# A change to a kernel

A Trainium2 kernel in Tile for eight cores. Each change is traced through the code before it is run; then its result is given, and at the end why.

## The inputs

From the reference program:

~~~python
D_MODEL = 2048
BATCH = 1
SEQ = 512
DEPTH = 1
DIFF_HEADS = 4
DIFF_QK_DIM = 64
DIFF_V_DIM = 2 * DIFF_QK_DIM
DIFF_WIDTH = DIFF_HEADS * DIFF_V_DIM
DIFF_QK_COLS = DIFF_HEADS * 2 * DIFF_QK_DIM
SWA_Q_HEADS = 8
SWA_KV_HEADS = 2
SWA_GROUP = SWA_Q_HEADS // SWA_KV_HEADS
SWA_HEAD_DIM = 64
SWA_WINDOW = 128
SWA_WIDTH = SWA_Q_HEADS * SWA_HEAD_DIM
SWA_KV_COLS = SWA_KV_HEADS * SWA_HEAD_DIM
RWKV_HEADS = 16
RWKV_HEAD_DIM = 64
RWKV_WIDTH = RWKV_HEADS * RWKV_HEAD_DIM
DECAY_LORA = 96
ICLR_LORA = 96
GATE_LORA = 256
RWKV_COLS = 3 * RWKV_WIDTH + DECAY_LORA + ICLR_LORA + GATE_LORA
MIX_WIDTH = DIFF_WIDTH + SWA_WIDTH + RWKV_WIDTH
IN_COLS = 2 * DIFF_QK_COLS + DIFF_WIDTH + SWA_WIDTH + 2 * SWA_KV_COLS + RWKV_COLS
FFN_HIDDEN = (8 * D_MODEL + 3 * 256 - 1) // (3 * 256) * 256
ALIBI_HEADS = DIFF_HEADS + SWA_Q_HEADS
Q_BLOCK = 128
NORM_EPS = 1e-5
RWKV_GN_EPS = 64e-5
NEG_INF = -1e30
kernel_name = 'hybrid_diffattn_swa_sink_rwkv7_swiglu'
~~~

The reference program's inputs, by name, type and shape, before any split over the cores:

~~~text
x: bfloat16 [1, 512, 2048]
attn_norm_g: bfloat16 [1, 2048]
w_in: bfloat16 [1, 2048, 5824]
diff_lambda: bfloat16 [1, 4, 64]
diff_subln_g: bfloat16 [1, 128]
swa_sinks: bfloat16 [1, 8]
rwkv_mu: bfloat16 [1, 3520]
rwkv_w0: bfloat16 [1, 1024]
rwkv_w2: bfloat16 [1, 96, 1024]
rwkv_a0: bfloat16 [1, 1024]
rwkv_a2: bfloat16 [1, 96, 1024]
rwkv_g2: bfloat16 [1, 256, 1024]
rwkv_k_k: bfloat16 [1, 1024]
rwkv_k_a: bfloat16 [1, 1024]
rwkv_r_k: bfloat16 [1, 16, 64]
rwkv_ln_w: bfloat16 [1, 1024]
rwkv_ln_b: bfloat16 [1, 1024]
w_out: bfloat16 [1, 2048, 2048]
ffn_norm_g: bfloat16 [1, 2048]
w_gate_up: bfloat16 [1, 2048, 11264]
w_down: bfloat16 [1, 5632, 2048]
final_norm_g: bfloat16 [2048]
~~~

## The kernel

This version passes the check below. Parts that the changes do not touch are left out, as marked.

~~~python
import contextlib
import ml_dtypes
import numpy as np
import concourse.bass as bass
from concourse import mybir
BF = mybir.dt.bfloat16
F32 = mybir.dt.float32
ALU = mybir.AluOpType
ACT = mybir.ActivationFunctionType
AX = mybir.AxisListType
GROUP = [list(range(8))]
C0 = float(np.exp(-0.5))
RW0 = 2304
SYNC = mybir.DependencyInfo(mybir.DependencyClass.Sync, mybir.DependencyReason.DATA)
def input_shard_spec():
    eight = ("core_a", "core_b", "hbm")
    spec = {
        "w_out": (None, None, eight),
        "w_down": (None, eight, None),
        "rwkv_r_k": (None, eight, None),
        "swa_sinks": (None, eight),
        "ffn_norm_g": (None, eight),
# ... lines 23 to 27 left out
    return spec
def _constants():
    i = np.arange(128)
    j = np.arange(64)
# ... lines 32 to 34 left out
    ident = np.eye(128)
# ... lines 36 to 57 left out
    bias = np.zeros((8, 128, 2, 896), np.float32)
# ... lines 59 to 71 left out
    bias = bias.reshape(1024, 1792).astype(ml_dtypes.bfloat16)
    return pack, sel, samep, bias
def kernel(tc, ins, outs):
    nc = tc.nc
    pid = nc.partition_id()
# ... lines 77 to 82 left out
    v, s, g, te = nc.vector, nc.scalar, nc.gpsimd, nc.tensor
# ... lines 84 to 86 left out
    PS = st.enter_context(tc.psum_pool(name="PS", bufs=1))
    NB = {"u": 3, "f": 2, "t": 1, "l": 2}
    def bank(dt=F32, shape=(128, 512), tag="u"):
        return PS.tile(list(shape), dt, name="bank" + tag, tag="bank" + tag, bufs=NB[tag])
    flip = [0]
    def evac(out, in_):
        flip[0] ^= 1
        if flip[0]:
            v.tensor_copy(out, in_)
        else:
            s.copy(out, in_)
    def after(dma, trig):
        tc.add_manual_dep(dma.ins, trig.ins.name, SYNC, reason="turn on the DMA engines")
    def w0t(name, shape, dt=BF, **kw):
        return W0.tile(list(shape), dt, name=name, **kw)
    cb = w0t("cb", [128, 704 + 128])
    ident = cb[:, 0:128]
    same64 = cb[:, 128:256]
    id64 = cb[:, 256:320]
# ... lines 106 to 110 left out
    nc.scalar.dma_start(out=cb[:, 0:128], in_=cpk[:, 0:128])
    nc.scalar.dma_start(out=prowA[:], in_=ins["attn_norm_g"][0, :].rearrange("(a b) -> a b", a=16))
    pcm = w0t("pcm", [128, 4])
    def flat(name, off=0, n=128):
        return ins[name][:].flatten()[bass.ds(off, n)].rearrange("(p a) -> p a", a=1)
    v.memset(pcm[:], 0.0)
    nc.scalar.dma_start(out=pcm[0:56, 3:4], in_=flat("rwkv_mu", pid * 56 + 3072, 56))
    for n in (1, 0, 2):
        nc.scalar.dma_start(out=pcm[:, n : n + 1], in_=flat("rwkv_mu", pid * 128 + 1024 * n))
    nc.scalar.dma_start(out=cb[:, 128:768], in_=cpk[:, 128:768])
    xts = []
    for tb in range(4):
        nc.sync.dma_start(out=wd[:, tb, :], in_=x[0, tb * 128 : (tb + 1) * 128, :])
        xts.append(wd[:, tb, :])
    stP1 = contextlib.ExitStack()
    P1 = stP1.enter_context(tc.sbuf_pool(name="P1", bufs=1, side="right"))
    stP2 = contextlib.ExitStack()
    mixd = w0t("mixd", [128, 8, 256])
    mixs = w0t("mixs", [128, 4, 512])
    w_o = w0t("w_o", [128, 16, 256])
    xs = w0t("xs", [128, 4, 256])
    bias = w0t("bias", [128, 2, 896])
    rsb = w0t("rsb", [128, 512], F32)
    rs4 = w0t("rs4", [128, 4], F32)
    cf = w0t("cf", [128, 256], F32)
    samep, identf = cf[:, 0:128], cf[:, 128:256]
    onesf = w0t("onesf", [8, 1], F32)
    dc = w0t("dc", [128, 32], F32)
    pc = w0t("pc", [128, 32], F32)
    pcb = w0t("pcb", [128, 14])
    pcl = w0t("pcl", [128, 6])
    pcf = w0t("pcf", [128, 6], F32)
    mixr = w0t("mixr", [128, 8, 512], tag="wide")
    P2 = stP2.enter_context(tc.sbuf_pool(name="P2", bufs=1, side="left"))
    xT = [P1.tile([128, 4, 512], BF, name="xT%d" % i) for i in range(4)]
    def wtile(off, n):
        return w_in[0, :, bass.ds(off, n)].rearrange("(c p) n -> p c n", p=128)
    def wt(name):
        return P1.tile([128, 16, 128], BF, name=name)
    wsqk_t, wva_t, wdk_t, wdq_t = wt("wsqk_t"), wt("wva_t"), wt("wdk_t"), wt("wdq_t")
    wv_t, wr_t, wk_t, wl_t = wt("wv_t"), wt("wr_t"), wt("wk_t"), wt("wl_t")
    hd = pid // 2
    half = pid % 2
    kvh = pid // 4
    pc_late = [(4, "r_k"), (5, "ln_w"), (6, "ln_b")]
    for n, nm in ((2, "k_k"), (0, "w0"), (1, "a0"), (3, "k_a")):
        g.dma_start(out=pcb[:, 5 + n : 6 + n], in_=flat("rwkv_" + nm))
    v.memset(wl_t[:, :, 56:64], 0.0)
    nc.sync.dma_start(out=wl_t[:, :, 0:56], in_=wtile(RW0 + 3072 + pid * 56, 56))
    nc.sync.dma_start(out=wl_t[:, :, 64:128], in_=wtile(2176 + kvh * 64, 64))
    nc.sync.dma_start(out=wk_t[:], in_=wtile(RW0 + 1024 + pid * 128, 128))
    nc.sync.dma_start(out=wr_t[:], in_=wtile(RW0 + pid * 128, 128))
    nc.sync.dma_start(out=wv_t[:], in_=wtile(RW0 + 2048 + pid * 128, 128))
    nc.sync.dma_start(out=wdk_t[:], in_=wtile(512 + hd * 128, 128))
    snk = w0t("snk", [128, 1])
    lam4 = w0t("lam4", [128, 256])
    v.memset(dc[:, 19:20], -0.5)
    v.memset(dc[:, 20:28], -0.5)
    mhalf = dc[:, 19:20]
    mhalf8 = dc[:, 20:28]
    v.memset(onesf[:], 1.0)
    scanm = P2.tile([128, 512], BF, name="scanm")
    v.memset(scanm[:], 1.0)
    v.memset(scanm[:].rearrange("p (c t) -> p c t", t=64)[:, :, 0:1], 0.0)
    v.tensor_copy(identf, ident)
    pcA = w0t("pcA", [128, 16], F32)
    pst = bank(BF, (128, 1024))
    te.transpose(pst[:, 0:16], prowA[:], ident[0:16, 0:16])
    v.tensor_copy(pcA[:], pst[:, 0:16])
    def spread(out, col, n, m):
        ps = bank(tag="l")
        w = 128 // m
        for c in range(n):
            for j in range(m):
                te.matmul(ps[j * w : j * w + w, c * 128 : c * 128 + 128],
                          lhsT=col(c, j).to_broadcast([128, w]), rhs=identf, start=True, stop=True)
        if out is not None:
            v.tensor_copy(out, ps[:])
        return ps
    ss4 = w0t("ss4", [128, 4], F32)
    for tb in range(4):
        junk = P2.tile([128, 2048], BF, name="junk", tag="pT")
        for c4 in range(4):
            pt = bank(BF, (128, 4, 128), tag="u" if c4 % 2 else "f")
            for ci in range(4):
                c = c4 * 4 + ci
                te.transpose(pt[:, ci, :], xts[tb][:, c * 128 : (c + 1) * 128], ident)
            if c4 == 3 and tb % 2 == 0:
                for ci in range(4):
# ... lines 200 to 226 left out
    rk_c, lnw_c, lnb_c, g08 = [pcf[:, 2 + i : 3 + i] for i in range(4)]
    om = [dc[:, i : i + 1] for i in range(4)]
    w0h, a0h = dc[:, 4:5], dc[:, 5:6]
    c2, c1 = dc[:, 6:7], dc[:, 7:8]
    def proj(w, m, tag="f"):
        ps = bank(tag=tag)
        for c in range(16):
            te.matmul(ps[0:m, :], lhsT=w[:, c, 0:m], rhs=xT[c // 4][:, c % 4, :], start=(c == 0), stop=(c == 15))
        return ps
    tms = [P2.tile([128, 513], F32, name="tm%d" % i) for i in range(2)]
# ... lines 237 to 239 left out
    def shift(ps, m, i, out):
        tm = tms[turn[0] % 2]
        turn[0] += 1
        v.tensor_mul(tm[0:m, 1:513], ps[0:m, :], rsb[0:m, :])
        o = P2.tile([128, 512], F32, name="tmo", bufs=2)
        s.activation(o[0:m, :], tm[0:m, 1:513], ACT.Copy, scale=om[i][0:m, :])
        return v.scalar_tensor_tensor(out[0:m, :], tm[0:m, 0:512], mu[i][0:m, :], o[0:m, :], op0=ALU.mult, op1=ALU.add)
    lmine = P2.tile([56, 512], BF, name="lmine")
    psl = proj(wl_t, 128)
    lmi = shift(psl, 56, 3, lmine)
    with tc.issue_after(lmi.ins):
        v.tensor_copy(pc[:, 5:9], pcb[:, 5:9])
        v.tensor_scalar(dc[:, 4:6], pc[:, 5:7], 0.5, None, op0=ALU.mult)
        v.tensor_scalar(dc[:, 6:7], pc[:, 8:9], 0.5, None, op0=ALU.mult)
        v.tensor_scalar(dc[:, 7:8], pc[:, 8:9], -0.5, 1.0, op0=ALU.mult, op1=ALU.add)
    vbT = P2.tile([128, 512], BF, name="vbT")
    v.tensor_mul(vbT[64:128, :], psl[64:128, :], rsb[64:128, :])
    lall = w0t("lall", [128, 8, 512], tag="wide")[0:56]
    with tc.collective(replica_groups=GROUP, shared_outs=[lall], sems=1) as cc:
        inc = cc.remote_dma_broadcast_einops(lall, lmine[:], remote_sem=cc.sems[0], repeat="R p f -> S p R f")
        trig = cc.last_trigger
        cc.wait_inc(cc.sems[0], inc, acquire=[lall])
    lora_dst = {}
    for nm, n in (("w2", 2), ("a2", 3), ("g2", 5)):
        lora_dst[nm] = P2.tile([56, n, 128], BF, name=nm + "p")
        g.memset(lora_dst[nm][:], 0.0)
    def lora_rows(nm, slot0, first, count):
        done = 0
        while done < count:
            j = first + done
            slot, p = j // 56, j % 56
            n = min(56 - p, count - done)
            nc.sync.dma_start(
                out=lora_dst[nm][p : p + n, slot - slot0, :], in_=ins["rwkv_" + nm][0, done : done + n, :]
            )
            done += n
    lora_rows("w2", 0, 0, 96)
    lora_rows("a2", 1, 96, 96)
    for o, off, n in (
        (wdq_t[:], hd * 128, 128),
        (wva_t[:], 1024 + hd * 128, 128),
        (wsqk_t[:, :, 0:64], 1536 + pid * 64, 64),
        (wsqk_t[:, :, 64:128], 2048 + kvh * 64, 64),
    ):
        after(nc.sync.dma_start(out=o, in_=wtile(off, n)), trig)
    lora_rows("g2", 3, 192, 256)
    w2p, a2p, g2p = lora_dst["w2"], lora_dst["a2"], lora_dst["g2"]
    nc.sync.dma_start(out=bias[:], in_=cbi[bass.ds(pid * 128, 128), :].rearrange("p (a b) -> p a b", a=2))
    nc.sync.dma_start(out=snk[:], in_=ins["swa_sinks"][:, :].to_broadcast([128, 1]))
    nc.sync.dma_start(
        out=lam4[:], in_=ins["diff_lambda"][:].flatten().rearrange("(a b) -> a b", a=1).to_broadcast([128, 256])
    )
    def t512(name, dt=BF, tag=None):
        return P2.tile([128, 512], dt, name=name, tag=tag or name)
    kT = t512("kT")
    shift(proj(wk_t, 128), 128, 1, kT)
    ksq = t512("ksq")
    s.activation(ksq[:], kT[:], ACT.Square, scale=kk_c)
    pss = bank()
    for c in range(4):
        te.matmul(pss[:, c * 2 : c * 2 + 2], lhsT=ksq[:, c * 128 : c * 128 + 128],
                  rhs=same64.rearrange("p (h n) -> p h n", h=2)[:, :, 0], start=True, stop=True)
    kss = P2.tile([128, 16], F32, name="kss")
    v.tensor_scalar(kss[:, 0:8], pss[:, 0:8], 1e-24, None, op0=ALU.max)
    g.tensor_tensor(kss[:, 8:16], kss[:, 0:8], mhalf8, op=ALU.pow)
    rn = spread(None, lambda c, j: kss[:, 8 + 2 * c + j : 9 + 2 * c + j], 4, 2)
    kkn = t512("kkn")
    v.scalar_tensor_tensor(kkn[:], kT[:], kk_c, rn[:], op0=ALU.mult, op1=ALU.mult)
    rT = t512("rT")
    shift(proj(wr_t, 128), 128, 0, rT)
    tw = P2.tile([56, 2, 512], BF, name="tw")
    s.activation(tw[:], lall[:, 0:2, :], ACT.Tanh)
    last = [None]
    def lora(wp, src, n, s0):
        ps = bank()
        for i in range(n):
            last[0] = te.matmul(ps[:], lhsT=wp[:, i, :], rhs=src[:, s0 + i, :], start=(i == 0), stop=(i == n - 1))
        return ps
    thw = t512("thw")
    s.activation(thw[:], lora(w2p, tw, 2, 0)[:], ACT.Tanh, bias=w0h, scale=0.5)
    tha = t512("tha")
    psa = lora(a2p, lall, 3, 1)
    s.activation(tha[:], psa[:], ACT.Tanh, bias=a0h, scale=0.5)
    vT = t512("vT")
    with tc.issue_after(last[0].ins):
        shift(proj(wv_t, 128), 128, 2, vT)
    sig = t512("sig", F32)
    v.tensor_scalar(sig[:], thw[:], 0.5, 0.5, op0=ALU.mult, op1=ALU.add)
    cs = t512("cs", F32)
    v.tensor_tensor_scan(cs[:], scanm[:], sig[:], 0.0, op0=ALU.mult, op1=ALU.add)
    Ep = P2.tile([128, 8, 65], F32, name="Ep")
    g.memset(Ep[:, :, 0:1], 1.0)
    E3 = t512("E3", F32)
    c64 = lambda ap: ap.rearrange("p (c t) -> p c t", t=64)
    s.activation(Ep[:, :, 1:65], c64(cs[:]), ACT.Exp, scale=-C0)
    expi = s.activation(E3[:], cs[:], ACT.Exp, scale=C0)
    kTd = P2.tile([128, 512], BF, name="kTd")
    v.tensor_mul(kTd[:], proj(wdk_t, 128)[:], rsb[:])
    qT = P2.tile([128, 256], BF, name="qT")
    psq = bank(tag="f")
    for c in range(16):
        te.matmul(psq[:, 0:256], lhsT=wdq_t[:, c, :], rhs=xT[c // 4][:, c % 4, bass.ds(half * 256, 256)],
                  start=(c == 0), stop=(c == 15))
    v.scalar_tensor_tensor(
        qT[:], psq[:, 0:256], 0.125, rsb[:, bass.ds(half * 256, 256)], op0=ALU.mult, op1=ALU.mult
    )
    ah = t512("ah")
    s.activation(ah[:], tha[:], ACT.Copy, scale=0.5, bias=0.5)
    b2 = t512("b2")
    g.tensor_mul(b2[:], ah[:], kkn[:])
    km = t512("km")
    s.activation(km[:], tha[:], ACT.Identity, scale=c2, bias=c1)
    g.tensor_mul(km[:], km[:], kT[:])
    ar = P2.tile([128, 2, 512], BF, name="ar")
    v.scalar_tensor_tensor(c64(ar[:, 0, :]), c64(kkn[:]), -1.0, Ep[:, :, 0:64], op0=ALU.mult, op1=ALU.mult)
    bh, kh = t512("bh"), t512("kh")
    v.tensor_mul(bh[:], b2[:], E3[:])
    v.tensor_mul(c64(ar[:, 1, :]), c64(rT[:]), Ep[:, :, 1:65])
    khi = v.tensor_mul(kh[:], km[:], E3[:])
    heads = (slice(0, 64), slice(64, 128))
    bc8 = lambda ap: ap.unsqueeze(1).to_broadcast([128, 8, 64])
    def unit(name, n=64, tag=None):
        return P2.tile([128, 8, n], BF, name=name, tag=tag or name, bufs=8 if tag else 1)
    def grid(fn, tag="u"):
        ps = bank(F32, (128, 8, 64), tag)
        for h in heads:
            for c in range(8):
                fn(ps, h, c)
        return ps
    Ad, Nn = unit("Ad", tag="ut"), unit("Nn")
    psA = grid(
        lambda ps, h, c: te.matmul(
            ps[h, c, :], lhsT=ar[h, 0, c * 64 : c * 64 + 64], rhs=bh[h, c * 64 : c * 64 + 64], start=True, stop=True
        )
    )
    v.tensor_mul(Ad[:], psA[:], bc8(lo16))
    v.tensor_mul(Nn[:], psA[:], bc8(lon))
    MB, MK = unit("MB"), unit("MK", 128)
    def cross(lhs, dst, low=None):
        for c0 in (0, 4):
            ps = bank(F32, (128, 4, 128))
            for h in heads:
                for c in range(4):
                    t = slice((c0 + c) * 64, (c0 + c) * 64 + 64)
                    te.matmul(ps[h, c, :], lhsT=lhs[h, t], rhs=ar[h, :, t], start=True, stop=True)
            if low is not None:
                v.tensor_mul(low[:, c0 : c0 + 4, :], ps[:, :, 0:64], up16.unsqueeze(1).to_broadcast([128, 4, 64]))
                v.tensor_mul(dst[:, c0 : c0 + 4, :], ps[:, :, 64:128], up2[:, 64:128].unsqueeze(1).to_broadcast([128, 4, 64]))
                continue
            v.tensor_mul(dst[:, c0 : c0 + 4, :], ps[:], up2.unsqueeze(1).to_broadcast([128, 4, 128]))
    Ld, IL = unit("Ld", tag="ut"), unit("IL", tag="ut")
    cross(bh, MB, Ld)
    v.tensor_add(IL[:], Ld[:], bc8(id64))
    def step(name, l, r, add=None):
        out = unit(name, tag="ut")
        ps = grid(lambda ps, h, c: te.matmul(ps[h, c, :], lhsT=l[h, c, :], rhs=r[h, c, :], start=True, stop=True))
        if add is None:
            s.copy(out[:], ps[:])
        else:
            v.tensor_add(out[:], ps[:], add[:])
        return out
# ... lines 401 to 403 left out
    RHS = unit("RHS", 128)
    Vn, Bn, Kn = unit("Vn"), unit("Bn"), unit("Kn")
    for src, dst in ((ar[:, 0, :], RHS[:, :, 0:64]), (vT[:], Vn[:]), (bh[:], Bn[:]), (kh[:], Kn[:])):
        pt = bank(BF, (128, 8, 64))
        for h in heads:
            for c in range(8):
                te.transpose(pt[h, c, :], src[h, c * 64 : c * 64 + 64], ident[h, h])
        evac(dst, pt[:])
    A4 = step("A4", L2, A2)
    L4 = step("L4", A2, L2)
    Q1 = step("Q1", A2, IL, IL)
    psx = grid(lambda ps, h, c: te.matmul(ps[h, c, :], lhsT=MK[h, c, 0:64], rhs=Vn[h, c, :], start=True, stop=True))
    evac(RHS[:, :, 64:128], psx[:])
    A8 = step("A8", L4, A4)
    Q2 = step("Q2", A4, Q1, Q1)
    DT = step("DT", A8, Q2, Q2)
    BT = step("BT", Nn, DT)
    Bm = step("Bm", DT, Nn)
    def apply(name, l, r, add):
        out = unit(name, 128)
        for c0 in (0, 4):
            ps = bank(F32, (128, 4, 128))
            for h in heads:
                for c in range(4):
                    te.matmul(ps[h, c, :], lhsT=l[h, c0 + c, :], rhs=r[h, c0 + c, :], start=True, stop=True)
            if add is None:
                evac(out[:, c0 : c0 + 4, :], ps[:])
            else:
                v.tensor_add(out[:, c0 : c0 + 4, :], ps[:], add[:, c0 : c0 + 4, :])
        return out
    R1 = apply("R1", DT, RHS, None)
    B2T = step("B2T", Bm, BT)
    R2 = apply("R2", BT, R1, R1)
    GW = apply("GW", B2T, R2, R2)
    MT = unit("MT")
    psM = grid(lambda ps, h, c: te.matmul(ps[h, c, :], lhsT=GW[h, c, 0:64], rhs=Bn[h, c, :], start=True, stop=True))
    v.tensor_add(MT[:], psM[:], bc8(id64))
    def build(ps, h, c, pairs):
        for i, (l, r) in enumerate(pairs):
            te.matmul(ps[h, c, :], lhsT=l, rhs=r, start=(c == 0 and i == 0), stop=False, skip_group_check=True)
    pN = grid(
        lambda ps, h, c: build(ps, h, c, [(Bn[h, c, :], GW[h, c, 64:128]), (Kn[h, c, :], Vn[h, c, :])]), tag="l"
    )
    psH = grid(
        lambda ps, h, c: te.matmul(ps[h, c, :], lhsT=GW[h, c, 0:64], rhs=MB[h, c, :], start=True, stop=True)
    )
    HT = unit("HT")
    v.tensor_add(HT[:], psH[:], c64(ar[:, 1, :]))
    psY = grid(
        lambda ps, h, c: build(
            ps, h, c, [(MB[h, c, :], GW[h, c, 64:128]), (MK[h, c, 64:128], Vn[h, c, :])]
        ),
        tag="l",
    )
    with tc.issue_after(khi.ins):
        v.tensor_copy(pcf[:, 0:5], pcl[:, 0:5])
        v.tensor_scalar(pcf[:, 5:6], pcl[:, 5:6], 0.8, None, op0=ALU.mult)
    sg = P2.tile([56, 5, 512], BF, name="sg")
    with tc.issue_after(expi.ins):
        s.activation(sg[:], lall[:, 3:8, :], ACT.Tanh, scale=0.5)
    psg = bank()
    for i in range(5):
        te.matmul(psg[:, 0:1], lhsT=g2p[:, i, :], rhs=ones[0:56, 0:1], start=(i == 0), stop=(i == 4))
    gsum = P2.tile([128, 1], F32, name="gsum")
    v.tensor_scalar(gsum[:], psg[:, 0:1], 0.5, None, op0=ALU.mult)
    gT = t512("gT")
    s.activation(gT[:], lora(g2p, sg, 5, 0)[:], ACT.Identity, scale=0.5, bias=gsum[:])
    rk = t512("rk")
    g.tensor_mul(rk[:], rT[:], km[:])
    rksel = P2.tile([128, 128], BF, name="rksel")
    v.tensor_scalar(rksel[:], same64, rk_c, None, op0=ALU.mult)
    psb = bank()
    te.matmul(psb[:], lhsT=rksel[:], rhs=rk[:], start=True, stop=True)
    bon = t512("bon")
    v.tensor_mul(bon[:], psb[:], vT[:])
    v.tensor_scalar(bon[:], bon[:], lnb_c, None, op0=ALU.add)
    ymix = t512("ymix")
    yn = unit("yn")
    bst = P2.tile([128, 8, 6], F32, name="bst")
    bag = P2.tile([128, 8, 2], F32, name="bag")
    brs = P2.tile([128, 8], F32, name="brs")
    S = None
    for c in range(8):
        if c:
            for h in heads:
                te.matmul(psY[h, c, :], lhsT=HT[h, c, :], rhs=S[h, :], start=False, stop=True, skip_group_check=True)
        if c < 7:
            if c:
                for h in heads:
                    te.matmul(
                        pN[h, c, :], lhsT=MT[h, c, :], rhs=S[h, :], start=False, stop=True, skip_group_check=True
                    )
            S = P2.tile([128, 64], BF, name="S%d" % c)
            s.activation(S[:], pN[:, c, :], ACT.Copy, scale=Ep[:, c, 64:65])
        v.bn_stats(bst[:, c, :], psY[:, c, :])
        v.bn_aggr(bag[:, c, :], bst[:, c, :])
    for c0, n in ((0, 4), (4, 2), (6, 2)):
        v.tensor_scalar(brs[:, c0 : c0 + n], bag[:, c0 : c0 + n, 1], 64e-5, None, op0=ALU.add)
        g.tensor_tensor(brs[:, c0 : c0 + n], brs[:, c0 : c0 + n], mhalf8[:, 0:n], op=ALU.pow)
        pt = bank(BF, (128, 4, 64))
        for i in range(n):
            c = c0 + i
            v.tensor_scalar(
                yn[:, c, :], psY[:, c, :], bag[:, c, 0:1], brs[:, c : c + 1], op0=ALU.subtract, op1=ALU.mult
            )
            for h in heads:
                te.transpose(pt[h, i, :], yn[h, c, :], ident[h, h])
        t = slice(c0 * 64, (c0 + n) * 64)
        v.scalar_tensor_tensor(
            bon[:, t], pt[:, 0:n, :].rearrange("p a b -> p (a b)"), lnw_c, bon[:, t], op0=ALU.mult, op1=ALU.add
        )
        v.tensor_mul(ymix[:, t], bon[:, t], gT[:, t])
    vaT = P2.tile([128, 512], BF, name="vaT")
    v.tensor_mul(vaT[:], proj(wva_t, 128)[:], rsb[:])
    vvd = P2.tile([128, 4, 128], BF, name="vvd")
    vvs = P2.tile([128, 4, 64], BF, name="vvs")
    pt = bank(BF, (128, 8, 128), tag="f")
    for tb in range(4):
        te.transpose(pt[:, tb, :], vaT[:, tb * 128 : tb * 128 + 128], ident)
        te.transpose(pt[:, 4 + tb, 0:64], vbT[64:128, tb * 128 : tb * 128 + 128], ident[64:128, 64:128])
    s.copy(vvd[:], pt[:, 0:4, :])
    s.copy(vvs[:], pt[:, 4:8, 0:64])
    v.tensor_copy(dc[:, 9:10], snk[:])
    snkf = dc[:, 9:10]
    lprod = P2.tile([128, 2, 64], F32, name="lprod")
    l4 = lam4[:].rearrange("p (a b n) -> p a b n", a=2, b=2)
    v.tensor_mul(lprod[:], l4[:, :, 0, :], l4[:, :, 1, :])
    v.tensor_reduce(dc[:, 10:12], lprod[:], axis=AX.X, op=ALU.add)
    s.activation(dc[:, 12:14], dc[:, 10:12], ACT.Exp)
    v.tensor_sub(dc[:, 14:15], dc[:, 13:14], dc[:, 12:13])
    v.tensor_scalar(dc[:, 15:16], dc[:, 14:15], -0.2, None, op0=ALU.add)
    nlam = dc[:, 15:16]
    def scores(lhs, rhs, w, b0, sink, scale):
        ps = bank(tag="f")
        te.matmul(ps[:, 0:w], lhsT=lhs, rhs=rhs, start=True, stop=False)
        for i in range(2):
            te.matmul(ps[:, 0:w], lhsT=ident, rhs=bias[:, i, b0 : b0 + w], start=False, stop=(i == 1))
        stt = P2.tile([128, 8], F32, name="stt", bufs=8)
        if sink is None:
            v.tensor_reduce(stt[:, 1:2], ps[:, 0:w], axis=AX.X, op=ALU.max, negate=True)
        else:
            v.tensor_reduce(stt[:, 0:1], ps[:, 0:w], axis=AX.X, op=ALU.max)
            v.tensor_scalar(stt[:, 1:2], stt[:, 0:1], sink, -1.0, op0=ALU.max, op1=ALU.mult)
        pe = P2.tile([128, 512], BF, name="pe", bufs=3)
        s.activation(pe[:, 0:w], ps[:, 0:w], ACT.Exp, bias=stt[:, 1:2], accum_out=stt[:, 2:3])
        den = stt[:, 2:3]
        if sink is not None:
            s.activation(stt[:, 3:4], sink, ACT.Exp, bias=stt[:, 1:2])
            v.tensor_add(stt[:, 4:5], stt[:, 2:3], stt[:, 3:4])
            den = stt[:, 4:5]
        v.reciprocal(stt[:, 5:6], den)
        if scale:
            v.tensor_scalar(pe[:, 0:w], pe[:, 0:w], stt[:, 5:6], None, op0=ALU.mult)
        return pe, stt
    def turned(pe, nk, dst):
        pt = bank(BF, (128, 8, 128), tag="t")
        for i in range(nk):
            te.transpose(pt[:, i, :], pe[:, i * 128 : i * 128 + 128], ident)
        evac(dst, pt[:, 0:nk, :])
    pT = P2.tile([128, 4, 4, 128], BF, name="pT")
    odn = P2.tile([128, 2, 128], F32, name="odn")
    ods = P2.tile([128, 2, 128], BF, name="ods")
    oss = P2.tile([128, 4], F32, name="oss")
    rec = {}
    for qb in range(2):
        for c in range(2):
            h = heads[c]
            pe, stt = scores(qT[h, qb * 128 : qb * 128 + 128], kTd[h, :], 512, 128 - 128 * qb, None, False)
            rec[c] = stt
            turned(pe, 4, pT[:, :, qb * 2 + c, :])
        po = bank(tag="f")
        for c in range(2):
            for kb in range(4):
                te.matmul(po[:, c * 128 : c * 128 + 128], lhsT=pT[:, kb, qb * 2 + c, :], rhs=vvd[:, kb, :],
                          start=(kb == 0), stop=(kb == 3))
        v.tensor_mul(rec[1][:, 6:7], rec[1][:, 5:6], nlam)
        v.tensor_scalar(odn[:, qb, :], po[:, 0:128], rec[0][:, 5:6], None, op0=ALU.mult)
        v.scalar_tensor_tensor(odn[:, qb, :], po[:, 128:256], rec[1][:, 6:7], odn[:, qb, :], op0=ALU.mult, op1=ALU.add)
        s.activation(ods[:, qb, :], odn[:, qb, :], ACT.Square, accum_out=oss[:, qb : qb + 1])
    v.tensor_scalar(oss[:, 0:2], oss[:, 0:2], 1.0 / 128, 1e-5, op0=ALU.mult, op1=ALU.add)
    g.tensor_tensor(oss[:, 2:4], oss[:, 0:2], mhalf8[:, 0:2], op=ALU.pow)
    pt = bank(BF, (128, 2, 128), tag="t")
    for qb in range(2):
        v.tensor_scalar(ods[:, qb, :], odn[:, qb, :], oss[:, 2 + qb : 3 + qb], None, op0=ALU.mult)
        te.transpose(pt[:, qb, :], ods[:, qb, :], ident)
    od = P2.tile([128, 2, 128], BF, name="od")
    s.activation(od[:], pt[:], ACT.Copy, scale=g08)
    qTs = P2.tile([64, 512], BF, name="qTs")
    kTs = P2.tile([64, 512], BF, name="kTs")
    psq = proj(wsqk_t, 128)
    v.scalar_tensor_tensor(qTs[:], psq[0:64, :], 0.125, rsb[0:64, :], op0=ALU.mult, op1=ALU.mult)
    v.tensor_mul(kTs[:], psq[64:128, :], rsb[64:128, :])
    stP1.close()
    pTs = P2.tile([128, 2, 512], BF, name="pTs")
    for qb in range(4):
        k0, nk, j0 = (0, 1, 128) if qb == 0 else (qb - 1, 2, 0)
        qs = slice(qb * 128, qb * 128 + 128)
        pe, _ = scores(qTs[:, qs], kTs[:, k0 * 128 : (k0 + nk) * 128], nk * 128, 640 + j0, snkf, True)
        turned(pe, nk, pTs[:, 0:nk, qs])
    po = bank(tag="f")
    for qb in range(4):
        qs = slice(qb * 128, qb * 128 + 128)
        kbs = [0] if qb == 0 else [qb - 1, qb]
        for i, kb in enumerate(kbs):
            te.matmul(po[0:64, qs], lhsT=vvs[:, kb, :], rhs=pTs[:, i, qs], start=(i == 0), stop=(i == len(kbs) - 1))
    osw = P2.tile([64, 512], BF, name="osw")
    evac(osw[:], po[0:64, :])
    with tc.collective(replica_groups=GROUP, shared_outs=[mixd[:], mixs[:]], sems=2, stream="attention") as cc:
        inc = cc.remote_dma_broadcast_einops(mixd[:], od[:].rearrange("p a b -> p (a b)"), remote_sem=cc.sems[0], repeat="R p f -> S p R f")
        inc2 = cc.remote_dma_broadcast_einops(
            mixs[:], osw[:], remote_sem=cc.sems[1], repeat="R (k p) f -> S (R p) k f", sizes={"k": 4}
        )
        cc.wait_inc(cc.sems[0], inc, acquire=[mixd[:]])
        cc.wait_inc(cc.sems[1], inc2, acquire=[mixs[:]])
    with tc.collective(replica_groups=GROUP, shared_outs=[mixr[:]], sems=1) as cc:
        inc = cc.remote_dma_broadcast_einops(mixr[:], ymix[:], remote_sem=cc.sems[0], repeat="R p f -> S p R f")
        cc.wait_inc(cc.sems[0], inc, acquire=[mixr[:]])
    wo = ins["w_out"]
    after(nc.sync.dma_start(out=w_o[:, 0:4, :], in_=wo[0, 0:512, :].rearrange("(c p) n -> p c n", p=128)), trig)
    for R in range(8):
        after(
            nc.sync.dma_start(
                out=w_o[R * 16 : (R + 1) * 16, 4:8, :],
                in_=wo[0, 512 + R * 64 : 512 + (R + 1) * 64, :].rearrange("(k p) n -> p k n", p=16),
            ),
            trig,
        )
    after(nc.sync.dma_start(out=w_o[:, 8:16, :], in_=wo[0, 1024:2048, :].rearrange("(c p) n -> p c n", p=128)), trig)
    after(
        nc.sync.dma_start(out=xs[:], in_=x[0, :, bass.ds(pid * 256, 256)].rearrange("(t p) n -> p t n", p=128)), trig
    )
    g.memset(wd[64:128, 5, :], 0.0)
    after(nc.sync.dma_start(out=wd[:, 0:5, :], in_=ins["w_down"][0, 0:640, :].rearrange("(c p) n -> p c n", p=128)), trig)
    after(nc.sync.dma_start(out=wd[0:64, 5, :], in_=ins["w_down"][0, 640:704, :]), trig)
    W3 = st.enter_context(tc.sbuf_pool(name="W3", bufs=1, side="right", reuse_waits="tile"))
    wgu = ins["w_gate_up"]
    after(nc.sync.dma_start(out=samep, in_=cfp[:, :]), trig)
    wg4 = [W3.tile([128, 4, 1408], BF, name="wg%d" % i) for i in range(4)]
# ... lines 642 to 651 left out
        for tb in range(4):
# ... lines 653 to 656 left out
    stP2.close()
    P3 = st.enter_context(tc.sbuf_pool(name="P3", bufs=1, side="left", reuse_waits="tile"))
    x2s = [P3.tile([128, 512], BF, name="x2s%d" % m) for m in range(2)]
    hxs = [P3.tile([128, 512], BF, name="hxs%d" % m) for m in range(2)]
    hx = [P3.tile([128, 8, 512], BF, name="hx%d" % m) for m in range(2)]
    sqs = [P3.tile([128, 512], BF, name="sqs%d" % m) for m in range(2)]
    ssm = P3.tile([1, 512], F32, name="ssm")
    ssa = P3.tile([8, 512], F32, name="ssa")
# ... lines 665 to 686 left out
    x2n = P3.tile([128, 4, 2, 128], BF, name="x2n")
    for m in range(2):
        pt = bank(BF, (128, 4, 128))
        for tb in range(4):
            te.transpose(pt[:, tb, :], x2s[m][:, tb * 128 : tb * 128 + 128], ident)
        evac(x2n[:, :, m, :], pt[:])
    rst = P3.tile([128, 512], F32, name="rst")
    rsx = P3.tile([128, 8], F32, name="rsx")
    def ffn_rstd():
        pr = bank(tag="t")
        for c in range(4):
            te.matmul(pr[:, c : c + 1], lhsT=ssa[:, c * 128 : c * 128 + 128], rhs=onesf[:], start=True, stop=True)
        v.tensor_scalar(rsx[:, 0:4], pr[:, 0:4], 1.0 / 2048, 1e-5, op0=ALU.mult, op1=ALU.add)
        g.tensor_tensor(rsx[:, 4:8], rsx[:, 0:4], mhalf8[:, 0:4], op=ALU.pow)
        spread(rst[:], lambda c, j: rsx[:, 4 + c : 5 + c], 4, 1)
    sel = P3.tile([128, 1024], BF, name="sel")
    after(nc.sync.dma_start(out=sel[:], in_=csl[:, :]), trig)
    gfin = P3.tile([128, 256], BF, name="gfin")
# ... lines 705 to 711 left out
    D = [P3.tile([128, 2048], BF, name="D", bufs=2) for _ in range(4)]
    rcv = [P3.tile([128, 2048], BF, name="rcv%d" % i) for i in range(4)]
    fin = [P3.tile([128, 8, 256], BF, name="fin%d" % i) for i in range(4)]
# ... lines 715 to 718 left out
    act = P3.tile([128, 6, 512], BF, name="act")
    g.memset(act[64:128, 5, :], 0.0)
    order = [(m, R) for m in range(2) for R in range(8)]
    rot = [0]
    def gate(off):
        ps = bank(tag="uuuffl"[rot[0] % 6])
        rot[0] += 1
        for i, (m, R) in enumerate(order):
            c = 2 * R + m
            te.matmul(ps[:], lhsT=wg4[c // 4][:, c % 4, off : off + 128], rhs=hx[m][:, R, :],
                      start=(i == 0), stop=(i == 15))
        return ps
    def glu(pg, pu, n, t):
        gn = P3.tile([128, 512], F32, name="gn", bufs=2)
        un = P3.tile([128, 512], BF, name="un", bufs=2)
        sv = P3.tile([128, 512], BF, name="sv", bufs=2)
        r0 = rst[0:n, :]
        v.tensor_mul(gn[0:n, :], pg, r0)
        s.activation(sv[0:n, :], gn[0:n, :], ACT.Silu)
        v.tensor_mul(un[0:n, :], pu, rst[128 - n : 128, :] if n == 64 else r0)
        v.tensor_mul(act[0:n, t, :], sv[0:n, :], un[0:n, :])
    ps = gate(640)
    ffn_rstd()
    glu(ps[0:64, :], ps[64:128, :], 64, 5)
    for t in range(5):
        pg, pu = gate(t * 128), gate(768 + t * 128)
        glu(pg[:], pu[:], 128, t)
    def down(tb):
        for n in range(4):
            ps = bank()
# ... lines 749 to 756 left out
        )
        cc.wait_inc(cc.sems[tb], inc, acquire=[rcv[tb][:]])
    def finish(tb):
        ps = bank(tag="f")
# ... lines 761 to 763 left out
        fj = P3.tile([128, 256], F32, name="fj", bufs=2)
        fs = P3.tile([128, 4], F32, name="fs", bufs=2)
        s.activation(fj[:], ps[:, 0:256], ACT.Square, accum_out=fs[:, 0:1])
        pt = bank(tag="f")
# ... lines 768 to 770 left out
        fo = P3.tile([128, 256], BF, name="fo", bufs=2)
        v.scalar_tensor_tensor(fo[:], ps[:, 0:256], fs[:, 2:3], gfin[:], op0=ALU.mult, op1=ALU.mult)
        inc = cc.remote_dma_broadcast_einops(fin[tb][:], fo[:], remote_sem=cc.sems[4 + tb], repeat="R p f -> S p R f")
        cc.wait_inc(cc.sems[4 + tb], inc, acquire=[fin[tb][:]])
        nc.sync.dma_start(
            out=outs[0][0, tb * 128 : (tb + 1) * 128, :].rearrange("(r p) (q c) -> (p q) r c", r=8, q=8),
# ... lines 777 to 789 left out
~~~

## The check

Each version is built for the chip and then run in the instruction-level simulator with its race detector on. The run must end, and the outputs must be finite and agree with the reference within bounds. A version can fail by a data race, a semaphore race, a deadlock, NaN or inf, wrong values, a read of memory that it has not written, or a refusal by the build. The simulator fills memory that was never written with NaN and refuses most reads of bytes that still belong to an earlier tile. Tile gives a tile its slot at its first write; tiles of one tag take their slots in the order in which the code first writes them, while other ready work may be reordered; a deadlock over slots is found when the kernel is built.

## Change 1, to the kernel above

~~~diff
--- before.py
+++ after.py
@@ -125,6 +125,7 @@
     stP1 = contextlib.ExitStack()
     P1 = stP1.enter_context(tc.sbuf_pool(name="P1", bufs=1, side="right"))
     stP2 = contextlib.ExitStack()
+    heads = (slice(0, 64), slice(64, 128))
     mixd = w0t("mixd", [128, 8, 256])
     mixs = w0t("mixs", [128, 4, 512])
     w_o = w0t("w_o", [128, 16, 256])
@@ -159,9 +160,9 @@
     nc.sync.dma_start(out=wl_t[:, :, 0:56], in_=wtile(RW0 + 3072 + pid * 56, 56))
     nc.sync.dma_start(out=wl_t[:, :, 64:128], in_=wtile(2176 + kvh * 64, 64))
     nc.sync.dma_start(out=wk_t[:], in_=wtile(RW0 + 1024 + pid * 128, 128))
+    nc.sync.dma_start(out=wdk_t[:], in_=wtile(512 + hd * 128, 128))
+    nc.sync.dma_start(out=wdq_t[:], in_=wtile(hd * 128, 128))
     nc.sync.dma_start(out=wr_t[:], in_=wtile(RW0 + pid * 128, 128))
-    nc.sync.dma_start(out=wv_t[:], in_=wtile(RW0 + 2048 + pid * 128, 128))
-    nc.sync.dma_start(out=wdk_t[:], in_=wtile(512 + hd * 128, 128))
     snk = w0t("snk", [128, 1])
     lam4 = w0t("lam4", [128, 256])
     v.memset(dc[:, 19:20], -0.5)
@@ -276,7 +277,7 @@
     lora_rows("w2", 0, 0, 96)
     lora_rows("a2", 1, 96, 96)
     for o, off, n in (
-        (wdq_t[:], hd * 128, 128),
+        (wv_t[:], RW0 + 2048 + pid * 128, 128),
         (wva_t[:], 1024 + hd * 128, 128),
         (wsqk_t[:, :, 0:64], 1536 + pid * 64, 64),
         (wsqk_t[:, :, 64:128], 2048 + kvh * 64, 64),
@@ -305,6 +306,16 @@
     rn = spread(None, lambda c, j: kss[:, 8 + 2 * c + j : 9 + 2 * c + j], 4, 2)
     kkn = t512("kkn")
     v.scalar_tensor_tensor(kkn[:], kT[:], kk_c, rn[:], op0=ALU.mult, op1=ALU.mult)
+    kTd = P2.tile([128, 512], BF, name="kTd")
+    v.tensor_mul(kTd[:], proj(wdk_t, 128)[:], rsb[:])
+    qT = P2.tile([128, 256], BF, name="qT")
+    psq = bank(tag="f")
+    for c in range(16):
+        te.matmul(psq[:, 0:256], lhsT=wdq_t[:, c, :], rhs=xT[c // 4][:, c % 4, bass.ds(half * 256, 256)],
+                  start=(c == 0), stop=(c == 15))
+    v.scalar_tensor_tensor(
+        qT[:], psq[:, 0:256], 0.125, rsb[:, bass.ds(half * 256, 256)], op0=ALU.mult, op1=ALU.mult
+    )
     rT = t512("rT")
     shift(proj(wr_t, 128), 128, 0, rT)
     tw = P2.tile([56, 2, 512], BF, name="tw")
@@ -320,9 +331,6 @@
     tha = t512("tha")
     psa = lora(a2p, lall, 3, 1)
     s.activation(tha[:], psa[:], ACT.Tanh, bias=a0h, scale=0.5)
-    vT = t512("vT")
-    with tc.issue_after(last[0].ins):
-        shift(proj(wv_t, 128), 128, 2, vT)
     sig = t512("sig", F32)
     v.tensor_scalar(sig[:], thw[:], 0.5, 0.5, op0=ALU.mult, op1=ALU.add)
     cs = t512("cs", F32)
@@ -333,16 +341,6 @@
     c64 = lambda ap: ap.rearrange("p (c t) -> p c t", t=64)
     s.activation(Ep[:, :, 1:65], c64(cs[:]), ACT.Exp, scale=-C0)
     expi = s.activation(E3[:], cs[:], ACT.Exp, scale=C0)
-    kTd = P2.tile([128, 512], BF, name="kTd")
-    v.tensor_mul(kTd[:], proj(wdk_t, 128)[:], rsb[:])
-    qT = P2.tile([128, 256], BF, name="qT")
-    psq = bank(tag="f")
-    for c in range(16):
-        te.matmul(psq[:, 0:256], lhsT=wdq_t[:, c, :], rhs=xT[c // 4][:, c % 4, bass.ds(half * 256, 256)],
-                  start=(c == 0), stop=(c == 15))
-    v.scalar_tensor_tensor(
-        qT[:], psq[:, 0:256], 0.125, rsb[:, bass.ds(half * 256, 256)], op0=ALU.mult, op1=ALU.mult
-    )
     ah = t512("ah")
     s.activation(ah[:], tha[:], ACT.Copy, scale=0.5, bias=0.5)
     b2 = t512("b2")
@@ -356,7 +354,56 @@
     v.tensor_mul(bh[:], b2[:], E3[:])
     v.tensor_mul(c64(ar[:, 1, :]), c64(rT[:]), Ep[:, :, 1:65])
     khi = v.tensor_mul(kh[:], km[:], E3[:])
-    heads = (slice(0, 64), slice(64, 128))
+    vT = t512("vT")
+    shift(proj(wv_t, 128), 128, 2, vT)
+    with tc.issue_after(khi.ins):
+        v.tensor_copy(pcf[:, 0:5], pcl[:, 0:5])
+        v.tensor_scalar(pcf[:, 5:6], pcl[:, 5:6], 0.8, None, op0=ALU.mult)
+    v.tensor_copy(dc[:, 9:10], snk[:])
+    snkf = dc[:, 9:10]
+    lprod = P2.tile([128, 2, 64], F32, name="lprod")
+    l4 = lam4[:].rearrange("p (a b n) -> p a b n", a=2, b=2)
+    v.tensor_mul(lprod[:], l4[:, :, 0, :], l4[:, :, 1, :])
+    v.tensor_reduce(dc[:, 10:12], lprod[:], axis=AX.X, op=ALU.add)
+    s.activation(dc[:, 12:14], dc[:, 10:12], ACT.Exp)
+    v.tensor_sub(dc[:, 14:15], dc[:, 13:14], dc[:, 12:13])
+    v.tensor_scalar(dc[:, 15:16], dc[:, 14:15], -0.2, None, op0=ALU.add)
+    nlam = dc[:, 15:16]
+    def scores(lhs, rhs, w, b0, sink, scale):
+        ps = bank(tag="u" if scale else "f")
+        te.matmul(ps[:, 0:w], lhsT=lhs, rhs=rhs, start=True, stop=False)
+        for i in range(2):
+            te.matmul(ps[:, 0:w], lhsT=ident, rhs=bias[:, i, b0 : b0 + w], start=False, stop=(i == 1))
+        stt = P2.tile([128, 8], F32, name="stt", bufs=8)
+        if sink is None:
+            v.tensor_reduce(stt[:, 1:2], ps[:, 0:w], axis=AX.X, op=ALU.max, negate=True)
+        else:
+            v.tensor_reduce(stt[:, 0:1], ps[:, 0:w], axis=AX.X, op=ALU.max)
+            v.tensor_scalar(stt[:, 1:2], stt[:, 0:1], sink, -1.0, op0=ALU.max, op1=ALU.mult)
+        pe = P2.tile([128, 512], BF, name="pe", bufs=3)
+        s.activation(pe[:, 0:w], ps[:, 0:w], ACT.Exp, bias=stt[:, 1:2], accum_out=stt[:, 2:3])
+        den = stt[:, 2:3]
+        if sink is not None:
+            s.activation(stt[:, 3:4], sink, ACT.Exp, bias=stt[:, 1:2])
+            v.tensor_add(stt[:, 4:5], stt[:, 2:3], stt[:, 3:4])
+            den = stt[:, 4:5]
+        v.reciprocal(stt[:, 5:6], den)
+        if scale:
+            v.tensor_scalar(pe[:, 0:w], pe[:, 0:w], stt[:, 5:6], None, op0=ALU.mult)
+        return pe, stt
+    def turned(pe, nk, dst):
+        pt = bank(BF, (128, 8, 128), tag="t")
+        for i in range(nk):
+            te.transpose(pt[:, i, :], pe[:, i * 128 : i * 128 + 128], ident)
+        evac(dst, pt[:, 0:nk, :])
+    pT = P2.tile([128, 4, 4, 128], BF, name="pT")
+    rec = {}
+    for qb in range(2):
+        for c in range(2):
+            h = heads[c]
+            pe, stt = scores(qT[h, qb * 128 : qb * 128 + 128], kTd[h, :], 512, 128 - 128 * qb, None, False)
+            rec[qb, c] = stt
+            turned(pe, 4, pT[:, :, qb * 2 + c, :])
     bc8 = lambda ap: ap.unsqueeze(1).to_broadcast([128, 8, 64])
     def unit(name, n=64, tag=None):
         return P2.tile([128, 8, n], BF, name=name, tag=tag or name, bufs=8 if tag else 1)
@@ -435,6 +482,38 @@
     B2T = step("B2T", Bm, BT)
     R2 = apply("R2", BT, R1, R1)
     GW = apply("GW", B2T, R2, R2)
+    vaT = P2.tile([128, 512], BF, name="vaT")
+    v.tensor_mul(vaT[:], proj(wva_t, 128)[:], rsb[:])
+    vvd = P2.tile([128, 4, 128], BF, name="vvd")
+    vvs = P2.tile([128, 4, 64], BF, name="vvs")
+    pt = bank(BF, (128, 8, 128), tag="f")
+    for tb in range(4):
+        te.transpose(pt[:, tb, :], vaT[:, tb * 128 : tb * 128 + 128], ident)
+        te.transpose(pt[:, 4 + tb, 0:64], vbT[64:128, tb * 128 : tb * 128 + 128], ident[64:128, 64:128])
+    s.copy(vvd[:], pt[:, 0:4, :])
+    s.copy(vvs[:], pt[:, 4:8, 0:64])
+    odn = P2.tile([128, 2, 128], F32, name="odn")
+    ods = P2.tile([128, 2, 128], BF, name="ods")
+    oss = P2.tile([128, 4], F32, name="oss")
+    for qb in range(2):
+        r0, r1 = rec[qb, 0], rec[qb, 1]
+        po = bank(tag="f")
+        for c in range(2):
+            for kb in range(4):
+                te.matmul(po[:, c * 128 : c * 128 + 128], lhsT=pT[:, kb, qb * 2 + c, :], rhs=vvd[:, kb, :],
+                          start=(kb == 0), stop=(kb == 3))
+        v.tensor_mul(r1[:, 6:7], r1[:, 5:6], nlam)
+        v.tensor_scalar(odn[:, qb, :], po[:, 0:128], r0[:, 5:6], None, op0=ALU.mult)
+        v.scalar_tensor_tensor(odn[:, qb, :], po[:, 128:256], r1[:, 6:7], odn[:, qb, :], op0=ALU.mult, op1=ALU.add)
+        s.activation(ods[:, qb, :], odn[:, qb, :], ACT.Square, accum_out=oss[:, qb : qb + 1])
+    v.tensor_scalar(oss[:, 0:2], oss[:, 0:2], 1.0 / 128, 1e-5, op0=ALU.mult, op1=ALU.add)
+    g.tensor_tensor(oss[:, 2:4], oss[:, 0:2], mhalf8[:, 0:2], op=ALU.pow)
+    pt = bank(BF, (128, 2, 128), tag="t")
+    for qb in range(2):
+        v.tensor_scalar(ods[:, qb, :], odn[:, qb, :], oss[:, 2 + qb : 3 + qb], None, op0=ALU.mult)
+        te.transpose(pt[:, qb, :], ods[:, qb, :], ident)
+    od = P2.tile([128, 2, 128], BF, name="od")
+    s.activation(od[:], pt[:], ACT.Copy, scale=g08)
     MT = unit("MT")
     psM = grid(lambda ps, h, c: te.matmul(ps[h, c, :], lhsT=GW[h, c, 0:64], rhs=Bn[h, c, :], start=True, stop=True))
     v.tensor_add(MT[:], psM[:], bc8(id64))
@@ -455,9 +534,6 @@
         ),
         tag="l",
     )
-    with tc.issue_after(khi.ins):
-        v.tensor_copy(pcf[:, 0:5], pcl[:, 0:5])
-        v.tensor_scalar(pcf[:, 5:6], pcl[:, 5:6], 0.8, None, op0=ALU.mult)
     sg = P2.tile([56, 5, 512], BF, name="sg")
     with tc.issue_after(expi.ins):
         s.activation(sg[:], lall[:, 3:8, :], ACT.Tanh, scale=0.5)
@@ -513,81 +589,6 @@
             bon[:, t], pt[:, 0:n, :].rearrange("p a b -> p (a b)"), lnw_c, bon[:, t], op0=ALU.mult, op1=ALU.add
         )
         v.tensor_mul(ymix[:, t], bon[:, t], gT[:, t])
-    vaT = P2.tile([128, 512], BF, name="vaT")
-    v.tensor_mul(vaT[:], proj(wva_t, 128)[:], rsb[:])
-    vvd = P2.tile([128, 4, 128], BF, name="vvd")
-    vvs = P2.tile([128, 4, 64], BF, name="vvs")
-    pt = bank(BF, (128, 8, 128), tag="f")
-    for tb in range(4):
-        te.transpose(pt[:, tb, :], vaT[:, tb * 128 : tb * 128 + 128], ident)
-        te.transpose(pt[:, 4 + tb, 0:64], vbT[64:128, tb * 128 : tb * 128 + 128], ident[64:128, 64:128])
-    s.copy(vvd[:], pt[:, 0:4, :])
-    s.copy(vvs[:], pt[:, 4:8, 0:64])
-    v.tensor_copy(dc[:, 9:10], snk[:])
-    snkf = dc[:, 9:10]
-    lprod = P2.tile([128, 2, 64], F32, name="lprod")
-    l4 = lam4[:].rearrange("p (a b n) -> p a b n", a=2, b=2)
-    v.tensor_mul(lprod[:], l4[:, :, 0, :], l4[:, :, 1, :])
-    v.tensor_reduce(dc[:, 10:12], lprod[:], axis=AX.X, op=ALU.add)
-    s.activation(dc[:, 12:14], dc[:, 10:12], ACT.Exp)
-    v.tensor_sub(dc[:, 14:15], dc[:, 13:14], dc[:, 12:13])
-    v.tensor_scalar(dc[:, 15:16], dc[:, 14:15], -0.2, None, op0=ALU.add)
-    nlam = dc[:, 15:16]
-    def scores(lhs, rhs, w, b0, sink, scale):
-        ps = bank(tag="f")
-        te.matmul(ps[:, 0:w], lhsT=lhs, rhs=rhs, start=True, stop=False)
-        for i in range(2):
-            te.matmul(ps[:, 0:w], lhsT=ident, rhs=bias[:, i, b0 : b0 + w], start=False, stop=(i == 1))
-        stt = P2.tile([128, 8], F32, name="stt", bufs=8)
-        if sink is None:
-            v.tensor_reduce(stt[:, 1:2], ps[:, 0:w], axis=AX.X, op=ALU.max, negate=True)
-        else:
-            v.tensor_reduce(stt[:, 0:1], ps[:, 0:w], axis=AX.X, op=ALU.max)
-            v.tensor_scalar(stt[:, 1:2], stt[:, 0:1], sink, -1.0, op0=ALU.max, op1=ALU.mult)
-        pe = P2.tile([128, 512], BF, name="pe", bufs=3)
-        s.activation(pe[:, 0:w], ps[:, 0:w], ACT.Exp, bias=stt[:, 1:2], accum_out=stt[:, 2:3])
-        den = stt[:, 2:3]
-        if sink is not None:
-            s.activation(stt[:, 3:4], sink, ACT.Exp, bias=stt[:, 1:2])
-            v.tensor_add(stt[:, 4:5], stt[:, 2:3], stt[:, 3:4])
-            den = stt[:, 4:5]
-        v.reciprocal(stt[:, 5:6], den)
-        if scale:
-            v.tensor_scalar(pe[:, 0:w], pe[:, 0:w], stt[:, 5:6], None, op0=ALU.mult)
-        return pe, stt
-    def turned(pe, nk, dst):
-        pt = bank(BF, (128, 8, 128), tag="t")
-        for i in range(nk):
-            te.transpose(pt[:, i, :], pe[:, i * 128 : i * 128 + 128], ident)
-        evac(dst, pt[:, 0:nk, :])
-    pT = P2.tile([128, 4, 4, 128], BF, name="pT")
-    odn = P2.tile([128, 2, 128], F32, name="odn")
-    ods = P2.tile([128, 2, 128], BF, name="ods")
-    oss = P2.tile([128, 4], F32, name="oss")
-    rec = {}
-    for qb in range(2):
-        for c in range(2):
-            h = heads[c]
-            pe, stt = scores(qT[h, qb * 128 : qb * 128 + 128], kTd[h, :], 512, 128 - 128 * qb, None, False)
-            rec[c] = stt
-            turned(pe, 4, pT[:, :, qb * 2 + c, :])
-        po = bank(tag="f")
-        for c in range(2):
-            for kb in range(4):
-                te.matmul(po[:, c * 128 : c * 128 + 128], lhsT=pT[:, kb, qb * 2 + c, :], rhs=vvd[:, kb, :],
-                          start=(kb == 0), stop=(kb == 3))
-        v.tensor_mul(rec[1][:, 6:7], rec[1][:, 5:6], nlam)
-        v.tensor_scalar(odn[:, qb, :], po[:, 0:128], rec[0][:, 5:6], None, op0=ALU.mult)
-        v.scalar_tensor_tensor(odn[:, qb, :], po[:, 128:256], rec[1][:, 6:7], odn[:, qb, :], op0=ALU.mult, op1=ALU.add)
-        s.activation(ods[:, qb, :], odn[:, qb, :], ACT.Square, accum_out=oss[:, qb : qb + 1])
-    v.tensor_scalar(oss[:, 0:2], oss[:, 0:2], 1.0 / 128, 1e-5, op0=ALU.mult, op1=ALU.add)
-    g.tensor_tensor(oss[:, 2:4], oss[:, 0:2], mhalf8[:, 0:2], op=ALU.pow)
-    pt = bank(BF, (128, 2, 128), tag="t")
-    for qb in range(2):
-        v.tensor_scalar(ods[:, qb, :], odn[:, qb, :], oss[:, 2 + qb : 3 + qb], None, op0=ALU.mult)
-        te.transpose(pt[:, qb, :], ods[:, qb, :], ident)
-    od = P2.tile([128, 2, 128], BF, name="od")
-    s.activation(od[:], pt[:], ACT.Copy, scale=g08)
     qTs = P2.tile([64, 512], BF, name="qTs")
     kTs = P2.tile([64, 512], BF, name="kTs")
     psq = proj(wsqk_t, 128)
@@ -600,7 +601,7 @@
         qs = slice(qb * 128, qb * 128 + 128)
         pe, _ = scores(qTs[:, qs], kTs[:, k0 * 128 : (k0 + nk) * 128], nk * 128, 640 + j0, snkf, True)
         turned(pe, nk, pTs[:, 0:nk, qs])
-    po = bank(tag="f")
+    po = bank()
     for qb in range(4):
         qs = slice(qb * 128, qb * 128 + 128)
         kbs = [0] if qb == 0 else [qb - 1, qb]
~~~

### Trace

1. Hunks in order.
 - `heads` is defined earlier, at the pool setup.
 - On the sync queue, `wdk_t` and `wdq_t` load before `wr_t`, and `wv_t` leaves the early list.
 - In the list gated by `trig`, `wv_t` replaces `wdq_t`.
 - The `kTd` and `qT` projections (bank tag "f") move up to just after `kkn`.
 - `vT`'s projection leaves the `issue_after(last[0].ins)` block and goes after `khi`.
 - The `pcf` copies, the `snk`/lambda work (`dc` columns 9 to 15), `scores`, `turned` and the four differential score blocks move to after `khi`; `rec` is keyed `[qb, c]`, and window scores use tag "u".
 - `vaT`, `vvd`, `vvs`, the `po` products, `odn`, `ods`, `oss` and `od` move to after `GW`.
 - The old copies go, and the window's `po` becomes `bank()`, tag "u".

2. Weights. `wdk_t` loads `wtile(512 + hd * 128, 128)` and `wdq_t` loads `wtile(hd * 128, 128)`, the offsets used before. `wv_t` gets `RW0 + 2048 + pid * 128`, also as before; for pid 7 that is 2304 + 2048 + 896 = 5248. Each tile has one full load of [128, 16, 128], traced before its `proj`. `hd` is defined above the moved `wdq_t` line, so no name is missing.

3. Does gating `wv_t` on `trig` close a cycle? `trig` needs `lmine`, which needs `proj(wl_t)`, `xT` and the `wl_t` load, which sits ahead of all gated DMAs on the sync queue. Behind the gated DMAs are the `g2` rows, `bias`, `snk` and `lam4`; none of them feeds `lmine`. On TensorE the order traced is `wl`, `wk`, `wdk`, `wdq`, `wr`, the LoRA products, then `wv`. The matmul that consumes the gated tile comes after the one `trig` needs. The graph runs one way only.

4. Removed `issue_after(last[0].ins)`. It only queued `vT`'s instructions behind the last LoRA matmul. The data edges (`wv_t`, `psum`, `rsb`, `tm`) are traced without it. `shift` still rotates `tms`: `wl` takes 0, `wk` 1, `wr` 0, `wv` 1, as before, so the zero column of each is still the one read. The readers of `vT` are the transposes into `Vn` and `bon`, both later in the code. The write precedes its readers.

5. Moved `kTd` and `qT`. They read `rsb`, `xT` and `half`, all set before `psl` is evacuated. `kTd` is [128, 512], and `qT` is [128, 256] from `psq[:, 0:256]`. Each vector instruction takes one PSUM input and one SBUF input, which the PSUM page of the Trainium skill allows.

6. "f" banks, two slots. Order of first writes: `psl`, `wk`, `wdk`, `psq`, `wr`, `wv`, four score banks, `vaT`, `pt`, two `po`, then `wsqk`. Is a slot held across a later request that must finish first? `psl` is last read by `vbT`, before `wk` is evacuated. Each score bank is freed by its reduce and its Exp; `scores` number 3 needs the bank of number 1, whose readers depend on nothing of a later block. Each `po` is freed by `odn` work, which needs `nlam` and the `stt` values, computed earlier. So no request waits on a later one.

7. "t" has one slot; through the window its users are `turned` four times, then `od`'s `pt`, then four window turns. Each is freed by its `evac` or by the `od` copy. The `od` bank needs `oss[:, 2:4]`, produced before its first transpose. `evac` alternates VectorE and ScalarE; both engines may read PSUM, and `dst` is SBUF throughout, so either choice is legal.

8. "u" has three slots. After the recurrence, the window scores take them in turn, and `po = bank()` follows as the fifth. `po` needs all of `pTs`, and its slot needs an earlier score bank, which is released by that score's Exp. The "l" pair stays for `pN` and `psY`; `rn` from `spread` uses "l" and is read by `kkn` before them. Nothing added takes "l".

9. Small tiles across the gap. `stt` has 8 buffers. The differential blocks take four and hold `[:, 5:6]` until `odn`; the window takes four more, total 8, so none has to wait for a slot. For qb = 0, `rec[0, 0]` and `rec[0, 1]` feed `r0` and `r1`; for qb = 1, the other two. With the old key `c` alone, the second trip would have replaced the first; the new key prevents that. `pe` has 3 buffers: block 4 needs block 1's, whose reader is its transposes. `pT` uses the slot of `junk` (4096 bytes per partition each); `junk`'s printed use is in the prologue.

10. `pT` indices: `qb * 2 + c` gives 0, 1, 2, 3, each written over all four key blocks before `po` reads `pT[:, kb, qb * 2 + c, :]`. All 16 blocks are written. `vvd[:, kb, :]` is filled by the copy of `pt[:, 0:4, :]` just above. `vvs` waits for the later window product.

11. Moved reads of constants. `g08` is `pcf[:, 5:6]`, written right after `khi` and read by `od` after `GW`. The `pcf` copies read `pcl`. Who loads `pcl`? The load is in omitted lines. Could it be lines 401 to 403, now behind the moved read? Those three lines must at least produce `A2` and `L2`, and `pcl` needs three `pc_late` columns plus columns 0, 1 and 5 from elsewhere. The printed lines do not settle it; `pc_late` is defined before the 200 to 226 gap, which has ample room. `snk` and `lam4` are loaded ahead of their moved reads, as is `bias`.

12. Dependence on `dc`. Columns 9 to 15 are written earlier now, next to live columns 19 to 27. The columns are disjoint, and Tile orders overlapping accesses. `mhalf8` is untouched by them.

13. PSUM groups. In `scores` the first matmul has `start=True` and the two bias matmuls add to the same columns; no second group opens in that bank. The first has 64 contraction rows and the others 128, into one bank. The Trainium skill's PSUM page warns of different row tiles of one tiling mode colliding. Changing the bank tag or the time leaves the three writes' shapes and columns alone; for c = 1 the row tile starts at partition 64. Does a 64-row matmul beside a full-array one fall under that warning? The skill does not say for mixed modes; no new pairing within a bank is created.

14. `issue_after` with `khi` and `expi`. The `pcf` copies go behind `khi` on VectorE; `khi` does not read `pcf`. `sg` goes behind `expi`, and its input `lall` is already acquired. No back edge appears. `sg` still precedes the `mixr` collective, which shares the tag "wide".

15. Pool lifetime. `wsqk_t`'s projection still runs before `stP1.close()`, and so do all moved readers of P1 tiles. The moved tiles keep their P2 shapes, so the space does not grow.

16. Weighing. No certain fault appears. The riskiest new access is the early read of `pcl`, whose writer is not printed; after it come the long-held `stt` slots, closed by `bufs=8` against exactly eight uses and by `rec[qb, c] = stt`. The forecast is that the version should end with correct values.

Verdict before the run: it passes the check (chance of passing: 87 in 100).

### Result

The version passed the check.

## Why change 1 passed

A near version read memory that it had not written, or went out of bounds:

~~~text
concourse.bass_interp.WorkerFailure: Worker process crashed during simulation: 1 (exit code 1), 2 (exit code 1), 3 (exit code 1), 4 (exit code 1), 5 (exit code 1), 6 (exit code 1), 7 (exit code 1), 8 (exit code 1)
Worker 1 raised RuntimeError: Attempt to read data for sbuf tensor pcf_139 (id: 23) accessed memory that's uninitialized
(The other workers' errors are in this exception's `raised`, and on stderr.)
~~~

From that version to this one:

~~~diff
--- before.py
+++ after.py
@@ -357,4 +357,7 @@
     vT = t512("vT")
     shift(proj(wv_t, 128), 128, 2, vT)
+    with tc.issue_after(khi.ins):
+        v.tensor_copy(pcf[:, 0:5], pcl[:, 0:5])
+        v.tensor_scalar(pcf[:, 5:6], pcl[:, 5:6], 0.8, None, op0=ALU.mult)
     v.tensor_copy(dc[:, 9:10], snk[:])
     snkf = dc[:, 9:10]
@@ -532,7 +535,4 @@
         tag="l",
     )
-    with tc.issue_after(khi.ins):
-        v.tensor_copy(pcf[:, 0:5], pcl[:, 0:5])
-        v.tensor_scalar(pcf[:, 5:6], pcl[:, 5:6], 0.8, None, op0=ALU.mult)
     sg = P2.tile([56, 5, 512], BF, name="sg")
     with tc.issue_after(expi.ins):
~~~

The place that could most easily have broken is the moved block that ends in `s.activation(od[:], pt[:], ACT.Copy, scale=g08)`. `g08` is the last entry of `[pcf[:, 2 + i : 3 + i] for i in range(4)]`, so `pcf[:, 5:6]`. In the kernel before the change, that read stood after the recurrence, and the `pcf` writes stood before it, after `psY`. The change moves the read up to just after `GW`, ahead of where the writes stood.

This version moves the writes too: `v.tensor_scalar(pcf[:, 5:6], pcl[:, 5:6], 0.8, None, op0=ALU.mult)` now comes right after `shift(proj(wv_t, 128), 128, 2, vT)`, in front of the read.

The near version left both `pcf` writes after `psY`. Its message says that a read of `pcf_139` met uninitialized memory. It does not name the instruction, but the writes stand there where they stood in the kernel that passed, and the read by `od` is the one `pcf` read that the change moves in front of them.

The deciding rule is that dependencies are tracked as instructions are traced, so a read traced before its write does not wait for that write, and `issue_after(khi.ins)` orders the writes only behind `khi`, not ahead of a reader.

The trace in hindsight. The forecast was right. Step 11 decided it: `g08` "written right after `khi` and read by `od` after `GW`". It gave this one sentence and ranked the `pcl` source above it in step 16, though the near version's fault was in `pcf`. 

Step 9 is right in "`pT` uses the slot of `junk`": `junk` is allocated with `tag="pT"` and the `pT` tile is named `pT`, so they share a tag, and "4096 bytes per partition each" is right too; only the accesses to `junk` stand in left-out lines.

Step 11's `pcl` loading rested on left-out lines; the pass settles that it is written before the moved copies. Step 13's mixed row tiles stay open for the chip.

To carry over. When a change moves a consumer earlier in a Tile kernel, look up the writer of every scale, bias and scalar column it reads, through its aliases such as `g08`, and check that each write is still traced before the read.
